# A change to a kernel

A Trainium2 kernel in Tile. Each change is traced through the code before it is run; then its result is given, and at the end why.

## The inputs

From the reference program:

~~~python
D_MODEL = 1024
BATCH = 1
SEQ = 1024
DEPTH = 1
N_HEADS_A = 4
HEAD_QK = 64
HEAD_V = 2 * HEAD_QK
ATTN_WIDTH = N_HEADS_A * HEAD_V
Q_BLOCK = 128
CONV_WIDTH = 512
CONV_KERNEL = 31
Q_COLS = N_HEADS_A * 2 * HEAD_QK
K_COLS = N_HEADS_A * 2 * HEAD_QK
V_COLS = ATTN_WIDTH
GLU_COLS = 2 * CONV_WIDTH
GATE_COLS = 2 * D_MODEL
IN_COLS = Q_COLS + K_COLS + V_COLS + GLU_COLS + GATE_COLS
D_FF = ((8 * D_MODEL + 3 * 256 - 1) // (3 * 256)) * 256
N_BUCKETS = 32
MAX_EXACT = 16
MAX_DISTANCE = 128
EPS = 1e-6
NEG_INF = -1e30
kernel_name = 'hybrid_diffattn_conformer_adaln_block'
_first_inputs = setup_inputs
_narrow_inputs = setup_inputs
~~~

The reference program's inputs, by name, type and shape:

~~~text
x: float32 [1, 1024, 1024]
c: float32 [1, 1024]
w_ada: float32 [1, 1024, 6144]
b_ada: float32 [1, 6144]
norm1_g: float32 [1, 1024]
norm2_g: float32 [1, 1024]
final_g: float32 [1024]
w_in: float32 [1, 1024, 4608]
lambda_q1: float32 [1, 64]
lambda_k1: float32 [1, 64]
lambda_q2: float32 [1, 64]
lambda_k2: float32 [1, 64]
rel_bias: float32 [32, 4]
attn_sub_g: float32 [1, 128]
w_o_attn: float32 [1, 512, 1024]
conv_w: float32 [1, 31, 512]
conv_b: float32 [1, 512]
conv_ln_g: float32 [1, 512]
conv_ln_b: float32 [1, 512]
w_o_conv: float32 [1, 512, 1024]
b_o_conv: float32 [1, 1024]
w_out: float32 [1, 1024, 1024]
w_ffn_in: float32 [1, 1024, 5632]
w_ffn_out: float32 [1, 2816, 1024]
~~~

## The kernel

This version passes the check below.

~~~python
import math
from contextlib import ExitStack
import concourse.bass as bass
import concourse.tile as tile
from concourse import mybir
from concourse.masks import make_identity
from concourse._compat import with_exitstack
F32 = mybir.dt.float32
F32R = mybir.dt.float32r
AF = mybir.ActivationFunctionType
ALU = mybir.AluOpType
AX = mybir.AxisListType
P = 128
S = 1024
D = 1024
KD = D // P
H = 4
DQ = 64
CONV = 31
NCV = 4
DFF = 2816
NFF = DFF // P
EPS = 1e-6
LAM_INIT = 0.8 - 0.6 * math.exp(0.0)
N_BUCKETS = 32
HB = 512
NSLOT = 32
NXS = 8
E2A = 500
NAD = 5
NCA = 1
AO = 1
CN = 7
AP = 7000
AW = 0
AA = 2
AG = 1
CVB = 512
A_MAX = 2.0 ** 64 * (1.0 - 2.0 ** -24)
SQ_MAX = 2.0 ** 118 * (1.0 - 2.0 ** -20)
O_BADA = 0
O_N1G = 48
O_N2G = 56
O_FG = 64
O_CB = 72
O_LNG = 76
O_LNB = 80
O_BOC = 84
O_SUBG = 92
O_CW = 93
N_VEC = O_CW + NCV * CONV
@with_exitstack
def tile_hybrid_block(ctx: ExitStack, tc: tile.TileContext, xT, vecs, cvec, lamv, relb, bsel, bmask, jrev,
                      w_ada, w_v, w_in, w_oa, w_oc, w_out, w_fi, w_fo, outT):
    nc = tc.nc
    V, A, T, G = nc.vector, nc.scalar, nc.tensor, nc.gpsimd
    const = ctx.enter_context(tc.tile_pool(name="const", bufs=1))
    wp = ctx.enter_context(tc.tile_pool(name="wp", bufs=2))
    tp = ctx.enter_context(tc.tile_pool(name="tp", bufs=4))
    sp = ctx.enter_context(tc.tile_pool(name="sp", bufs=NSLOT))
    dp = ctx.enter_context(tc.tile_pool(name="dp", bufs=1, space=bass.MemoryType.DRAM))
    def slot(name, dt=F32):
        return sp.tile([P, S], dt, tag="s4", name=name)
    def t2(name, dt=F32):
        return tp.tile([P, HB], dt, tag="t2", name=name)
    def table(name, after):
        with tc.issue_after(after.ins):
            return A.preload_act_table_set(name)
    def ln_exp_table(after):
        return table("natural_log_exp_and_others", after)
    def hf_sl(hf):
        return slice(hf * HB, (hf + 1) * HB)
    def split_hi(dst, src, scale=1.0):
        return A.activation(dst, src, AF.Copy, scale=scale)
    def split(hi, lo, src):
        split_hi(hi, src)
        V.tensor_tensor(out=lo, in0=src, in1=hi.bitcast(F32), op=ALU.subtract)
    def load_w(src, n, name):
        raw = wp.tile([P, D], F32, tag="wraw", name=f"wr_{name}")
        hi = wp.tile([P, D], F32R, tag="whi", name=f"wh_{name}")
        lo = wp.tile([P, D], F32R, tag="wlo", name=f"wl_{name}")
        nc.sync.dma_start(raw[:, :n], src)
        split(hi[:, :n], lo[:, :n], raw[:, :n])
        return hi, lo
    def mm3(out, sh, sl, mh, ml, start, stop):
        T.matmul(out, sh, mh, start=start, stop=False)
        T.matmul(out, sh, ml, start=False, stop=False)
        T.matmul(out, sl, mh, start=False, stop=stop)
    def gemm_half(ps, w, acts, hf):
        n = len(acts)
        for k, (ah, al) in enumerate(acts):
            ks = slice(k * P, (k + 1) * P)
            mm3(ps, w[0][:, ks], w[1][:, ks], ah[:, hf_sl(hf)], al[:, hf_sl(hf)], k == 0, k == n - 1)
    def sum_squares(st, m, src, n=KD):
        sq = t2("sq")
        last = A.activation(sq, src, AF.Square)
        if m == 0:
            sum_squares.acc = sq
        elif m < n - 1:
            V.tensor_tensor(out=sum_squares.acc, in0=sum_squares.acc, in1=sq, op=ALU.add)
        if m >= n - 2:
            T.matmul(st, ones, sq if m == n - 1 else sum_squares.acc, start=(m == n - 2), stop=(m == n - 1))
        return last
    def rstd_from(pss, scale, after=None):
        if after is not None:
            table("natural_log", after)
        rs = []
        for ps in pss:
            r = t2("rstd")
            rs.append(r)
            lns = A.activation(r, ps, AF.Ln, bias=eps, scale=scale)
        with tc.issue_after(lns.ins):
            for r in rs:
                A.activation(r, r, AF.Exp, scale=-0.5)
        return rs
    def col(g, k):
        return cols[:, g * KD + k:g * KD + k + 1]
    def ada_sum(g, k, ch):
        i = g * KD + k
        part = tp.tile([P, 1], F32, tag="part", name="part", bufs=4)
        for j, (acc, init) in enumerate(((col(g, k), bada[:, i:i + 1]), (part, 0.0))):
            js = hf_sl(j)
            V.tensor_tensor_reduce(out=ch[:, js], in0=ch[:, js], in1=crow[:, js], scale=1.0, scalar=init,
                                   op0=ALU.mult, op1=ALU.add, accum_out=acc)
        if g in (1, 4):
            og = (O_N1G if g == 1 else O_N2G) + k
            V.scalar_tensor_tensor(out=col(g, k), in0=col(g, k), scalar=part, in1=vec[:, og:og + 1], op0=ALU.add,
                                   op1=ALU.mult)
        else:
            V.tensor_tensor(out=col(g, k), in0=col(g, k), in1=part, op=ALU.add)
    ada_todo = [(g, k) for g in (2, 4, 3, 5) for k in range(KD)]
    def ada_step(pool, bufs):
        if ada_todo:
            g, k = ada_todo.pop(0)
            prio = tc.cur_priority
            tc.cur_priority = prio + AP
            ch = pool.tile([P, D], F32, tag="ada1", name="ada1", bufs=bufs)
            nc.sync.dma_start(ch, w_ada[g, k])
            ada_sum(g, k, ch)
            tc.cur_priority = prio
    def conv_fill(p):
        prio = tc.cur_priority
        tc.cur_priority = prio + 6000
        cv.append(slot(f"cv{p}"))
        cw = O_CW + p * CONV
        for a in range(0, S, CVB):
            out = cv[p]
            V.tensor_scalar(out=out[:, a:a + CVB], in0=u[p][:, a:a + CVB], scalar1=vec[:, cw + CONV - 1:cw + CONV],
                            scalar2=vec[:, O_CB + p:O_CB + p + 1], op0=ALU.mult, op1=ALU.add)
            for s in range(1, CONV):
                lo = max(a, s)
                V.scalar_tensor_tensor(out=out[:, lo:a + CVB], in0=u[p][:, lo - s:a + CVB - s],
                                       scalar=vec[:, cw + CONV - 1 - s:cw + CONV - s], in1=out[:, lo:a + CVB],
                                       op0=ALU.mult, op1=ALU.add)
        tc.cur_priority = prio
    vec = const.tile([P, N_VEC], F32, name="vec")
    nc.sync.dma_start(vec, vecs)
    ident = const.tile([P, P], F32, name="ident")
    ones = const.tile([P, P], F32, name="ones")
    G.memset(ones, 1.0)
    make_identity(nc, ident)
    eps = const.tile([P, 1], F32, name="eps")
    G.memset(eps, EPS)
    eps64 = const.tile([P, 1], F32, name="eps64")
    G.memset(eps64, EPS * 2.0 ** -64)
    heps = const.tile([P, 1], F32, name="heps")
    G.memset(heps, EPS * 2.0 ** -3)
    crow = const.tile([P, D], F32, name="crow")
    nc.sync.dma_start(crow, cvec.partition_broadcast(P))
    silu_c = A.activation(crow, crow, AF.Silu)
    ln_exp_table(silu_c)
    bada = const.tile([P, 6 * KD], F32, name="bada")
    V.tensor_copy(bada, vec[:, O_BADA:O_BADA + 6 * KD])
    for g in (1, 4):
        V.tensor_scalar(out=bada[:, g * KD:(g + 1) * KD], in0=bada[:, g * KD:(g + 1) * KD], scalar1=1.0, scalar2=None,
                        op0=ALU.add)
    cols = const.tile([P, 6 * KD], F32, name="cols")
    hhi = [slot(f"hhi{k}", F32R) for k in range(KD)]
    hlo = [slot(f"hlo{k}", F32R) for k in range(KD)]
    hacts = list(zip(hhi, hlo))
    vf = []
    aT = []
    u = []
    cv = []
    with tc.tile_pool(name="psS", bufs=2, space=bass.MemoryType.PSUM) as psS, \
            tc.tile_pool(name="psG", bufs=2, space=bass.MemoryType.PSUM) as psG, \
            tc.tile_pool(name="psT", bufs=2, space=bass.MemoryType.PSUM) as psT:
        def bankT(name):
            return psT.tile([P, HB], F32, tag="T", name=name)
        def bankG(name):
            return psG.tile([P, HB], F32, tag="G", name=name)
        def rms_stat(get):
            ps = bankT("stat")
            for k in range(KD):
                sq = t2("sq")
                A.activation(sq, get(k), AF.Square)
                T.matmul(ps, ones, sq, start=(k == 0), stop=(k == KD - 1))
            return rstd_from([ps], 1.0 / D)[0]
        def make_h(k, hf, xf, rstd, eng):
            hs = hf_sl(hf)
            eng.tensor_tensor(out=xf, in0=xf, in1=rstd, op=ALU.mult)
            A.activation(xf, xf, AF.Identity, bias=col(0, k), scale=col(1, k))
            split(hhi[k][:, hs], hlo[k][:, hs], xf)
        def qk_tiles(h):
            return ([slot(f"qp{h}{j}", F32R) for j in range(2)], [slot(f"kd{h}{j}", F32R) for j in range(2)],
                    slot(f"kl{h}", F32R))
        def rows(j):
            return slice(j * DQ, (j + 1) * DQ)
        def evac_q(ps, qk, hf):
            hs = hf_sl(hf)
            for j in range(2):
                q = qk[0][j]
                split_hi(q[rows(j), hs], ps[rows(j)], -0.125)
                V.scalar_tensor_tensor(out=q[rows(1 - j), hs], in0=ps[rows(j)], scalar=-0.125,
                                       in1=q.bitcast(F32)[rows(j), hs], op0=ALU.mult, op1=ALU.subtract)
        def evac_k(ps, qk, hf):
            hs = hf_sl(hf)
            for j in range(2):
                kd = qk[1][j]
                split_hi(kd[rows(j), hs], ps[rows(j)])
                split_hi(kd[rows(1 - j), hs], ps[rows(j)])
                V.tensor_tensor(out=qk[2][rows(j), hs], in0=ps[rows(j)], in1=kd.bitcast(F32)[rows(j), hs],
                                op=ALU.subtract)
        def evac_v(ps, t):
            for h in range(H):
                split_hi(vf[h][:, t * P:(t + 1) * P], ps[:, h * P:(h + 1) * P])
        with tc.tile_pool(name="st", bufs=2) as st:
            def xtile(k, hf):
                t = st.tile([P, HB], F32, tag="xs", name=f"xs{k}", bufs=8)
                nc.sync.dma_start(t, xT[k][:, hf_sl(hf)])
                return t
            def ada_load():
                k = len(adas)
                adas.append([])
                for g in range(2):
                    ch = st.tile([P, D], F32, tag="ada", name="adac", bufs=NAD)
                    nc.sync.dma_start(ch, w_ada[g, k])
                    adas[k].append(ch)
            def wv_load():
                k = len(wvh)
                wl = slot(f"wvl{k}", F32R)
                wh = slot(f"wvh{k}", F32R)
                wr = wp.tile([P, D], F32, tag="wraw", name="wvr")
                nc.sync.dma_start(wr.rearrange("p (a n) -> p a n", a=2), w_v[k:k + 2].rearrange("a p n -> p a n"))
                split(wh, wl, wr)
                wvh.extend([wh[:, 0:HB], wh[:, HB:S]])
                wvl.extend([wl[:, 0:HB], wl[:, HB:S]])
            warm = bankT("warm")
            for _ in range(20):
                T.matmul(warm[:, 0:P], ones, ones, start=True, stop=True)
            adas, wvh, wvl = [], [], []
            ada_load()
            xs = [xtile(k, 0) for k in range(KD)]
            wv_load()
            ada_load()
            ada_load()
            qk = qk_tiles(0)
            rstd0 = rms_stat(lambda k: xs[k])
            xs1 = []
            wqk = []
            for k in range(KD):
                for g in range(2):
                    ada_sum(g, k, adas[k][g])
                make_h(k, 0, xs[k], rstd0, G)
                if k == 0:
                    vps = [psS.tile([P, S], F32, tag="S", name="vacc") for _ in range(2)]
                    wqk = [load_w(w_in[j * H], D, f"qk0{j}") for j in range(2)]
                    gps = [bankG("g0q"), bankG("g0k")]
                ks = slice(k * P, (k + 1) * P)
                for t in range(4):
                    tcs = slice(t * P, (t + 1) * P)
                    mm3(vps[t // 2][:, hf_sl(t % 2)], hhi[k][:, tcs], hlo[k][:, tcs], wvh[k], wvl[k],
                        k == 0, k == KD - 1)
                for j, w in enumerate(wqk):
                    mm3(gps[j], w[0][:, ks], w[1][:, ks], hhi[k][:, 0:HB], hlo[k][:, 0:HB], k == 0, k == KD - 1)
                if k % 2 == 1 and k < KD - 1:
                    wv_load()
                if k + 3 < KD:
                    ada_load()
                xs1.append(xtile(k, 1))
            vf.extend(slot(f"vf{h}") for h in range(H))
            rstd1 = rms_stat(lambda k: xs1[k])
            for t in range(4):
                evac_v(vps[t // 2][:, hf_sl(t % 2)], t)
            evac_q(gps[0], qk, 0)
            evac_k(gps[1], qk, 0)
            for k in range(KD):
                make_h(k, 1, xs1[k], rstd1, V)
            gps = [bankG("g1q"), bankG("g1k")]
            vps = [psS.tile([P, S], F32, tag="S", name="vacc") for _ in range(2)]
            for k in range(KD):
                ks = slice(k * P, (k + 1) * P)
                for j, w in enumerate(wqk):
                    mm3(gps[j], w[0][:, ks], w[1][:, ks], hhi[k][:, HB:S], hlo[k][:, HB:S], k == 0, k == KD - 1)
                for t in range(4, 8):
                    tcs = slice(t * P, (t + 1) * P)
                    mm3(vps[t // 2 - 2][:, hf_sl(t % 2)], hhi[k][:, tcs], hlo[k][:, tcs], wvh[k], wvl[k],
                        k == 0, k == KD - 1)
            evac_q(gps[0], qk, 1)
            evac_k(gps[1], qk, 1)
            for t in range(4, 8):
                evac_v(vps[t // 2 - 2][:, hf_sl(t % 2)], t)
        ax = ctx.enter_context(ExitStack())
        wt = ax.enter_context(tc.tile_pool(name="wt", bufs=8))
        Bw = wt.tile([P, H, 2 * P], F32, name="Bw", tag="Bw", bufs=1)
        nlam = const.tile([P, 1], F32, name="nlam")
        g08 = const.tile([P, 1], F32, name="g08")
        lt = t2("lt")[:, 0:4 * DQ].rearrange("p (a n) -> p a n", a=4)
        nc.sync.dma_start(lt, lamv.partition_broadcast(P))
        le = tp.tile([P, 2], F32, tag="le", name="le", bufs=1)
        for j in range(2):
            V.tensor_tensor(out=lt[:, 2 * j, :], in0=lt[:, 2 * j, :], in1=lt[:, 2 * j + 1, :], op=ALU.mult)
            V.tensor_reduce(out=le[:, j:j + 1], in_=lt[:, 2 * j, :], axis=AX.X, op=ALU.add)
        A.activation(le, le, AF.Exp)
        V.tensor_tensor(out=nlam, in0=le[:, 0:1], in1=le[:, 1:2], op=ALU.subtract)
        V.tensor_scalar(out=nlam, in0=nlam, scalar1=LAM_INIT, scalar2=-1.0, op0=ALU.add, op1=ALU.mult)
        V.tensor_scalar(out=g08, in0=vec[:, O_SUBG:O_SUBG + 1], scalar1=(1.0 - LAM_INIT) * 2.0 ** -32, scalar2=None,
                        op0=ALU.mult)
        rb = tp.tile([N_BUCKETS, H], F32, tag="rb", name="rb", bufs=1)
        nc.sync.dma_start(rb, relb)
        bs = t2("bs")
        nc.sync.dma_start(bs[:N_BUCKETS, 0:384], bsel)
        bm = t2("bm")
        nc.sync.dma_start(bm[:H, 0:384], bmask)
        bps = bankT("bps")
        T.matmul(bps[:H, 0:384], rb, bs[:N_BUCKETS, 0:384], start=True, stop=True)
        V.tensor_tensor(out=bm[:H, 0:384], in0=bps[:H, 0:384], in1=bm[:H, 0:384], op=ALU.add)
        brow = dp.tile([H, 384], F32, name="brow")
        nc.sync.dma_start(brow, bm[:H, 0:384])
        jr = t2("jr")
        nc.sync.dma_start(jr[:, 0:P], jrev)
        for hp in range(0, H, 2):
            hk = t2("hk")
            for j in range(2):
                r0 = brow[hp + j:hp + j + 1, 0:256]
                nc.sync.dma_start(hk[:, j * 2 * P:(j + 1) * 2 * P],
                                  bass.AP(tensor=r0.tensor, offset=r0.offset, ap=[[1, P], [1, 2 * P]]))
            hps = bankT("hps")
            T.matmul(hps, jr[:, 0:P], hk, start=True, stop=True)
            V.tensor_copy(Bw[:, hp:hp + 2, :].rearrange("p a n -> p (a n)"), hps)
        def gemm_qk(h):
            qk = qk_tiles(h)
            for j, ev in ((1, evac_k), (0, evac_q)):
                w = load_w(w_in[j * H + h], D, f"qk{h}{j}")
                for hf in range(2):
                    ps = bankG("gqk")
                    gemm_half(ps, w, hacts, hf)
                    ev(ps, qk, hf)
            return qk
        def softmax_block(h, i, qk):
            n = (i + 1) * P
            qs = slice(i * P, (i + 1) * P)
            mn = tp.tile([P, 4], F32, tag="mn", name="mn", bufs=4)
            ls = tp.tile([P, 2], F32, tag="ls", name="ls", bufs=4)
            w0 = max(0, i - 1) * P
            bw = Bw[:, h, :] if i >= 1 else Bw[:, h, P:2 * P]
            def scores(j, ps):
                q, kd, kl = qk[0][j], qk[1][j], qk[2]
                for c0 in range(0, n, HB):
                    cs = slice(c0, min(n, c0 + HB))
                    T.matmul(ps[:, cs], q[:, qs], kd[:, cs], start=True, stop=False)
                    T.matmul(ps[:, cs], q[rows(j), qs], kl[rows(j), cs], start=False, stop=True)
            def softmax(j, ps, e):
                init = mn[:, 2 + j:3 + j] if i >= 2 else 3.0e38
                V.tensor_tensor_reduce(out=ps[:, w0:n], in0=ps[:, w0:n], in1=bw, scale=1.0, scalar=init,
                                       op0=ALU.add, op1=ALU.min, accum_out=mn[:, j:j + 1])
                return A.activation(e[:, :n], ps[:, :n], AF.Exp, bias=mn[:, j:j + 1], scale=-1.0,
                                    accum_out=ls[:, j:j + 1])
            if n <= HB:
                pt = psS.tile([P, S], F32, tag="S", name="sc")
                et = wt.tile([P, S], F32, tag="e", name="e", bufs=4)
                pss = [pt[:, hf_sl(j)] for j in range(2)]
                es = [et[:, hf_sl(j)] for j in range(2)]
                for j in range(2):
                    scores(j, pss[j])
                if i >= 2:
                    V.tensor_reduce(out=mn[:, 2:4], in_=pt.rearrange("p (j n) -> p j n", j=2)[:, :, 0:w0], axis=AX.X,
                                    op=ALU.min)
                for j in range(2):
                    last = softmax(j, pss[j], es[j])
            else:
                es = []
                for j in range(2):
                    ps = psS.tile([P, S], F32, tag="S", name="sc")
                    scores(j, ps)
                    V.tensor_reduce(out=mn[:, 2 + j:3 + j], in_=ps[:, 0:w0], axis=AX.X, op=ALU.min)
                    e = wt.tile([P, S], F32, tag="e", name="e", bufs=4)
                    last = softmax(j, ps, e)
                    es.append(e)
            V.reciprocal(ls, ls)
            if n >= E2A:
                V.tensor_tensor(out=ls[:, 1:2], in0=ls[:, 1:2], in1=nlam, op=ALU.mult)
                last = A.activation(es[1][:, :n], es[1][:, :n], AF.Copy, scale=ls[:, 1:2])
            else:
                V.tensor_scalar(out=es[1][:, :n], in0=es[1][:, :n], scalar1=ls[:, 1:2], scalar2=nlam, op0=ALU.mult,
                                op1=ALU.mult)
            V.scalar_tensor_tensor(out=es[0][:, :n], in0=es[0][:, :n], scalar=ls[:, 0:1], in1=es[1][:, :n],
                                   op0=ALU.mult, op1=ALU.add)
            return es[0], last
        def av_pair(h, jp, ws, vh, vl):
            tiles = []
            for t in range(jp + 1):
                last = t == jp
                wps = bankT("wps")
                for kb in (2 * t, 2 * t + 1):
                    for qi in range(2):
                        if kb > 2 * jp + qi:
                            continue
                        c0 = (kb - 2 * t) * 2 * P + qi * P
                        if last and kb == 2 * jp + 1:
                            c0 = 2 * P
                        T.transpose(wps[:, c0:c0 + P], ws[qi][:, kb * P:(kb + 1) * P], ident)
                n = 3 * P if last else 4 * P
                th = wt.tile([P, HB], F32R, tag="wt", name="wth")
                tl = wt.tile([P, HB], F32R, tag="wt", name="wtl")
                split(th[:, :n], tl[:, :n], wps[:, :n])
                tiles.append((th, tl))
            av = bankT("av")
            nkb = 2 * jp + 2
            for kb in range(nkb):
                th, tl = tiles[kb // 2]
                ks = slice(kb * P, (kb + 1) * P)
                if kb == nkb - 1:
                    o, cs = av[:, P:2 * P], slice(2 * P, 3 * P)
                else:
                    o, cs = av[:, 0:2 * P], slice((kb % 2) * 2 * P, (kb % 2) * 2 * P + 2 * P)
                mm3(o, vh[:, ks], vl[:, ks], th[:, cs], tl[:, cs], kb == 0, kb == nkb - 1)
            V.tensor_scalar(out=aT[h][:, jp * 2 * P:(jp + 1) * 2 * P], in0=av[:, 0:2 * P], scalar1=A_MAX, scalar2=-A_MAX,
                            op0=ALU.min, op1=ALU.max)
        def a_norm(h, hf):
            hs = hf_sl(hf)
            af = aT[h][:, hs]
            sq = t2("asq")
            A.activation(sq, af, AF.Square, scale=2.0 ** -5)
            ps = bankT("astat")
            T.matmul(ps, ones, sq, start=True, stop=True)
            sc = 2.0 ** (10 - 7 - 64)
            r = t2("arstd")
            A.activation(r, ps, AF.Ln, bias=eps64, scale=sc)
            A.activation(r, r, AF.Exp, scale=-0.5)
            last = A.activation(sq, r, AF.Square)
            V.scalar_tensor_tensor(out=sq, in0=ps, scalar=heps, in1=sq, op0=ALU.add, op1=ALU.mult)
            A.activation(sq, sq, AF.Copy, bias=1.5, scale=-0.5 * sc)
            V.tensor_tensor(out=r, in0=r, in1=sq, op=ALU.mult)
            V.scalar_tensor_tensor(out=r, in0=ps, scalar=SQ_MAX, in1=r, op0=ALU.is_lt, op1=ALU.mult)
            V.scalar_tensor_tensor(out=af, in0=af, scalar=g08, in1=r, op0=ALU.mult, op1=ALU.mult)
            return last
        def glu(p):
            ut = slot(f"u{p}")
            gt = slot(f"gt{p}")
            u.append(ut)
            for i, t in ((0, ut), (1, gt)):
                w = load_w(w_in[2 * H + NCV * i + p], D, f"gl{p}{i}")
                for hf in range(2):
                    ps = bankG("gl")
                    gemm_half(ps, w, hacts, hf)
                    A.activation(t[:, hf_sl(hf)], ps, AF.Copy)
            return gt
        for h in range(H):
            aT.append(slot(f"a{h}"))
            vh = slot(f"vh{h}", F32R)
            vl = slot(f"vl{h}", F32R)
            split(vh, vl, vf[h])
            for jp in range(3, -1, -1):
                ws = [softmax_block(h, 2 * jp + qi, qk) for qi in range(2)]
                av_pair(h, jp, [w for w, _ in ws], vh, vl)
                if AA >= 4 or AA > jp:
                    ada_step(wt, 1)
                if jp == 2:
                    a_norm(h, 1)
                elif jp == 0:
                    last = a_norm(h, 0)
            gt = glu(h)
            with tc.issue_after(last.ins):
                sig = A.activation(gt, gt, AF.Sigmoid)
            if h < H - 1:
                ln_exp_table(sig)
            V.tensor_tensor(out=u[h], in0=u[h], in1=gt, op=ALU.mult)
            if h < NCA:
                conv_fill(h)
            if h < H - 1:
                qk = gemm_qk(h + 1)
        ax.close()
    with tc.tile_pool(name="ps2", bufs=6, space=bass.MemoryType.PSUM) as ps2, \
            tc.tile_pool(name="ps3", bufs=2, space=bass.MemoryType.PSUM) as ps3, \
            tc.tile_pool(name="sx", bufs=NXS) as sx:
        def xslot(name, dt=F32):
            return sx.tile([P, S], dt, tag="x4", name=name)
        def bank(name):
            return ps2.tile([P, HB], F32, tag="B", name=name)
        def bank3(name):
            return ps3.tile([P, HB], F32, tag="C", name=name)
        aacts = []
        for h in range(H):
            th = slot(f"ah{h}", F32R)
            tl = slot(f"al{h}", F32R)
            split(th, tl, aT[h])
            aacts.append((th, tl))
        for p in range(NCA, NCV):
            conv_fill(p)
        cacts = []
        def conv_norm():
            mus = []
            for hf in range(2):
                hs = hf_sl(hf)
                ps = bank3("mu")
                for p in range(NCV):
                    T.matmul(ps, ones, cv[p][:, hs], start=(p == 0), stop=(p == NCV - 1))
                mu = t2("mu")
                A.activation(mu, ps, AF.Copy, scale=1.0 / (NCV * P))
                mus.append(mu)
            pvs = []
            for hf in range(2):
                hs = hf_sl(hf)
                pv = bank3("var")
                for p in range(NCV):
                    cf = cv[p][:, hs]
                    V.tensor_tensor(out=cf, in0=cf, in1=mus[hf], op=ALU.subtract)
                    sq = t2("csq")
                    last = A.activation(sq, cf, AF.Square)
                    T.matmul(pv, ones, sq, start=(p == 0), stop=(p == NCV - 1))
                pvs.append(pv)
            rs = rstd_from(pvs, 1.0 / (NCV * P), last)
            for p in range(NCV):
                ch, cl = slot(f"cvh{p}", F32R), slot(f"cvl{p}", F32R)
                cacts.append((ch, cl))
                for hf in range(2):
                    cf = cv[p][:, hf_sl(hf)]
                    V.tensor_tensor(out=cf, in0=cf, in1=rs[hf], op=ALU.mult)
                A.activation(cv[p], cv[p], AF.Silu, bias=vec[:, O_LNB + p:O_LNB + p + 1],
                             scale=vec[:, O_LNG + p:O_LNG + p + 1])
                split(ch, cl, cv[p])
        GA = 2 * H + 2 * NCV
        y = []
        for m in range(KD):
            yf = xslot(f"y{m}")
            y.append(yf)
            wg = load_w(w_in[GA + m], D, f"ga{m}")
            for hf in range(2):
                ps = bank("ga")
                gemm_half(ps, wg, hacts, hf)
                A.activation(yf[:, hf_sl(hf)], ps, AF.Sigmoid)
            wo = load_w(w_oa[m], HB, f"oa{m}")
            for hf in range(2):
                ps = bank("oa")
                gemm_half(ps, wo, aacts, hf)
                V.tensor_tensor(out=yf[:, hf_sl(hf)], in0=ps, in1=yf[:, hf_sl(hf)], op=ALU.mult)
        sgcs = []
        for m in range(KD):
            if m == CN:
                conv_norm()
            wg = load_w(w_in[GA + KD + m], D, f"gc{m}")
            sg = slot(f"sgc{m}")
            sgcs.append(sg)
            for hf in range(2):
                ps = bank("gc")
                gemm_half(ps, wg, hacts, hf)
                A.activation(sg[:, hf_sl(hf)], ps, AF.Sigmoid)
                if AG:
                    ada_step(sx, 2)
        if CN == KD:
            conv_norm()
        yacts = []
        for m in range(KD):
            wo = load_w(w_oc[m], HB, f"oc{m}")
            yh = slot(f"yh{m}", F32R)
            yl = slot(f"yl{m}", F32R)
            yacts.append((yh, yl))
            if AO:
                ada_step(sx, 2)
            for hf in range(2):
                hs = hf_sl(hf)
                sg = sgcs[m][:, hs]
                ps = bank("oc")
                gemm_half(ps, wo, cacts, hf)
                V.scalar_tensor_tensor(out=sg, in0=ps, scalar=vec[:, O_BOC + m:O_BOC + m + 1],
                                       in1=sg, op0=ALU.add, op1=ALU.mult)
                V.tensor_tensor(out=sg, in0=y[m][:, hs], in1=sg, op=ALU.add)
                split(yh[:, hs], yl[:, hs], sg)
        x1 = [slot(f"x1_{m}") for m in range(KD)]
        h2hi = [slot(f"h2h{m}", F32R) for m in range(KD)]
        h2lo = [slot(f"h2l{m}", F32R) for m in range(KD)]
        for hf in range(2):
            hs = hf_sl(hf)
            st = bank3("st2")
            for m in range(KD):
                nc.sync.dma_start(x1[m][:, hs], xT[m][:, hs])
                w = load_w(w_out[m], D, f"wo{hf}{m}")
                if AW:
                    ada_step(sx, 2)
                ps = bank("wo")
                gemm_half(ps, w, yacts, hf)
                V.scalar_tensor_tensor(out=x1[m][:, hs], in0=ps, scalar=col(2, m), in1=x1[m][:, hs],
                                       op0=ALU.mult, op1=ALU.add)
                last = sum_squares(st, m, x1[m][:, hs])
            r = rstd_from([st], 1.0 / D, last)[0]
            for m in range(KD):
                lf = t2("h2f")
                V.tensor_tensor(out=lf, in0=x1[m][:, hs], in1=r, op=ALU.mult)
                A.activation(lf, lf, AF.Identity, bias=col(3, m), scale=col(4, m))
                split(h2hi[m][:, hs], h2lo[m][:, hs], lf)
        h2acts = [(h2hi[m], h2lo[m]) for m in range(KD)]
        GS = 4
        groups = [list(range(a, min(a + GS, NFF))) for a in range(0, NFF, GS)]
        for gi, grp in enumerate(groups):
            g_acts = []
            for f in grp:
                wg = load_w(w_fi[f], D, f"fg{f}")
                wu = load_w(w_fi[NFF + f], D, f"fu{f}")
                gh = slot(f"gh{f}", F32R)
                gl = slot(f"gl{f}", F32R)
                for hf in range(2):
                    hs = hf_sl(hf)
                    ada_step(sx, 2)
                    pg = bank("fg")
                    gemm_half(pg, wg, h2acts, hf)
                    sg = t2("fsg")
                    A.activation(sg, pg, AF.Silu)
                    pu = bank("fu")
                    gemm_half(pu, wu, h2acts, hf)
                    lf = t2("gf")
                    V.tensor_tensor(out=lf, in0=pu, in1=sg, op=ALU.mult)
                    split(gh[:, hs], gl[:, hs], lf)
                g_acts.append((gh, gl))
            n = len(grp)
            last = gi == len(groups) - 1
            if not last:
                for m in range(KD):
                    w = load_w(w_fo[m][:, grp[0] * P:(grp[0] + n) * P], n * P, f"fo{gi}{m}")
                    for hf in range(2):
                        hs = hf_sl(hf)
                        ps = bank("fo")
                        gemm_half(ps, w, g_acts, hf)
                        V.scalar_tensor_tensor(out=x1[m][:, hs], in0=ps, scalar=col(5, m), in1=x1[m][:, hs],
                                               op0=ALU.mult, op1=ALU.add)
            else:
                wl = []
                for q in range(0, KD, S // (n * P)):
                    nm = S // (n * P)
                    lo = slot("fol", F32R)
                    hi = slot("foh", F32R)
                    raw = wp.tile([P, D], F32, tag="wraw", name="for")
                    nc.sync.dma_start(raw.rearrange("p (m c) -> p m c", m=nm),
                                      w_fo[q:q + nm, :, grp[0] * P:(grp[0] + n) * P].rearrange("m p c -> p m c"))
                    split(hi, lo, raw)
                    for i in range(nm):
                        wl.append((hi[:, i * n * P:(i + 1) * n * P], lo[:, i * n * P:(i + 1) * n * P]))
                for hf in range(2):
                    hs = hf_sl(hf)
                    stf = bank3("stf")
                    for m in range(KD):
                        ps = bank("fo")
                        gemm_half(ps, wl[m], g_acts, hf)
                        V.scalar_tensor_tensor(out=x1[m][:, hs], in0=ps, scalar=col(5, m), in1=x1[m][:, hs],
                                               op0=ALU.mult, op1=ALU.add)
                        last_sq = sum_squares(stf, m, x1[m][:, hs])
                    r = rstd_from([stf], 1.0 / D, last_sq)[0]
                    for m in range(KD):
                        V.scalar_tensor_tensor(out=x1[m][:, hs], in0=x1[m][:, hs], scalar=vec[:, O_FG + m:O_FG + m + 1],
                                               in1=r, op0=ALU.mult, op1=ALU.mult)
                        nc.sync.dma_start(outT[m][:, hs], x1[m][:, hs])
def _bias_consts():
    import numpy as np
    j = np.arange(384)
    dist = 255 - j
    n = np.maximum(dist, 0)
    large = 16 + (np.log(np.maximum(n, 1).astype(np.float32) / np.float32(16))
                  / np.float32(math.log(128 / 16)) * np.float32(16)).astype(np.int32)
    bucket = np.where(n < 16, n, np.minimum(large, N_BUCKETS - 1))
    sel = np.zeros((N_BUCKETS, 384), np.float32)
    for i in range(384):
        if dist[i] >= 0:
            sel[bucket[i], i] -= 1.0
            sel[N_BUCKETS - 1, i] += 1.0
    mask = np.where(dist < 0, np.float32(1e30), np.float32(0.0)).astype(np.float32)
    return sel, np.ascontiguousarray(np.broadcast_to(mask, (H, 384)))
def kernel(x, c, w_ada, b_ada, norm1_g, norm2_g, final_g, w_in, lambda_q1, lambda_k1, lambda_q2, lambda_k2,
           rel_bias, attn_sub_g, w_o_attn, conv_w, conv_b, conv_ln_g, conv_ln_b, w_o_conv, b_o_conv,
           w_out, w_ffn_in, w_ffn_out):
    import numpy as np
    import concourse.bacc as bacc
    from concourse.bass_utils import run_bass_kernel_spmd
    def slabs(w):
        k, n = w.shape
        return np.ascontiguousarray(np.transpose(w.reshape(k // P, P, n // P, P), (2, 1, 0, 3))).reshape(n // P, P, k)
    def vcol(v):
        return np.transpose(np.reshape(v, (-1, P)))
    asn = np.asarray
    x, c, w_ada, w_in = asn(x), asn(c), asn(w_ada), asn(w_in)
    xT = np.ascontiguousarray(np.transpose(x[0])).reshape(KD, P, S)
    cw = np.transpose(asn(conv_w)[0].reshape(CONV, NCV, P), (2, 1, 0)).reshape(P, NCV * CONV)
    vecs = np.ascontiguousarray(np.concatenate(
        [vcol(asn(b_ada)[0]), vcol(asn(norm1_g)[0]), vcol(asn(norm2_g)[0]), vcol(asn(final_g)), vcol(asn(conv_b)[0]),
         vcol(asn(conv_ln_g)[0]), vcol(asn(conv_ln_b)[0]), vcol(asn(b_o_conv)[0]), vcol(asn(attn_sub_g)[0]),
         cw], axis=1))
    lamv = np.ascontiguousarray(np.concatenate(
        [asn(lambda_q1)[0], asn(lambda_k1)[0], asn(lambda_q2)[0], asn(lambda_k2)[0]])).reshape(4, DQ)
    sel, mask = _bias_consts()
    wada = np.ascontiguousarray(np.transpose(w_ada[0])).reshape(6, KD, P, D)
    wv = np.ascontiguousarray(w_in[0][:, 1024:1536]).reshape(KD, P, HB)
    wi = slabs(np.concatenate([w_in[0][:, :1024], w_in[0][:, 1536:]], axis=1))
    named = [
        ("xT", xT), ("vecs", vecs), ("cvec", np.ascontiguousarray(c[0])), ("lamv", lamv), ("relb", np.ascontiguousarray(asn(rel_bias))),
        ("bsel", sel), ("bmask", mask), ("jrev", np.ascontiguousarray(np.eye(P, dtype=np.float32)[::-1])), ("w_ada", wada), ("w_v", wv), ("w_in", wi),
        ("w_oa", slabs(asn(w_o_attn)[0])), ("w_oc", slabs(asn(w_o_conv)[0])), ("w_out", slabs(asn(w_out)[0])),
        ("w_fi", slabs(asn(w_ffn_in)[0])), ("w_fo", slabs(asn(w_ffn_out)[0])),
    ]
    nc = bacc.Bacc("TRN2", target_bir_lowering=False, num_devices=1)
    arrays, args = {}, []
    for n, a in named:
        arrays[f"in_{n}"] = a
        args.append(nc.dram_tensor(f"in_{n}", a.shape, mybir.dt.from_np(a.dtype), kind="ExternalInput").ap())
    out = nc.dram_tensor("out_0_dram", (KD, P, S), F32, kind="ExternalOutput").ap()
    with tile.TileContext(nc) as tc:
        tile_hybrid_block(tc, *args, out)
    print("SCHED", tc.stats.sim_time_ns)
    r = run_bass_kernel_spmd(nc, [arrays], core_ids=[0])
    oT = r.results[0]["out_0_dram"]
    return np.ascontiguousarray(np.transpose(oT.reshape(D, S))).reshape(1, S, D)
~~~

## The check

Each version is built for the chip and then run in the instruction-level simulator with its race detector on. The run must end, and the outputs must be finite and agree with the reference within bounds. A version can fail by a data race, a semaphore race, a deadlock, NaN or inf, wrong values, a read of memory that it has not written, or a refusal by the build. The simulator fills memory that was never written with NaN and refuses most reads of bytes that still belong to an earlier tile. Tile gives a tile its slot at its first write; tiles of one tag take their slots in the order in which the code first writes them, while other ready work may be reordered; a deadlock over slots is found when the kernel is built.

## Change 1, to the kernel above

~~~diff
--- before.py
+++ after.py
@@ -29,13 +29,14 @@
 E2A = 500
 NAD = 5
 NCA = 1
+CVB = 512
+AA = 0
+AP = 7000
+AP2 = 0
 AO = 1
+AO2 = 2
+AW = 1
 CN = 7
-AP = 7000
-AW = 0
-AA = 2
-AG = 1
-CVB = 512
 A_MAX = 2.0 ** 64 * (1.0 - 2.0 ** -24)
 SQ_MAX = 2.0 ** 118 * (1.0 - 2.0 ** -20)
 O_BADA = 0
@@ -129,11 +130,11 @@
         else:
             V.tensor_tensor(out=col(g, k), in0=col(g, k), in1=part, op=ALU.add)
     ada_todo = [(g, k) for g in (2, 4, 3, 5) for k in range(KD)]
-    def ada_step(pool, bufs):
+    def ada_step(pool, bufs, low):
         if ada_todo:
             g, k = ada_todo.pop(0)
             prio = tc.cur_priority
-            tc.cur_priority = prio + AP
+            tc.cur_priority = prio + low
             ch = pool.tile([P, D], F32, tag="ada1", name="ada1", bufs=bufs)
             nc.sync.dma_start(ch, w_ada[g, k])
             ada_sum(g, k, ch)
@@ -464,8 +465,8 @@
             for jp in range(3, -1, -1):
                 ws = [softmax_block(h, 2 * jp + qi, qk) for qi in range(2)]
                 av_pair(h, jp, [w for w, _ in ws], vh, vl)
-                if AA >= 4 or AA > jp:
-                    ada_step(wt, 1)
+                if AA > jp:
+                    ada_step(wt, 1, AP)
                 if jp == 2:
                     a_norm(h, 1)
                 elif jp == 0:
@@ -556,18 +557,18 @@
                 ps = bank("gc")
                 gemm_half(ps, wg, hacts, hf)
                 A.activation(sg[:, hf_sl(hf)], ps, AF.Sigmoid)
-                if AG:
-                    ada_step(sx, 2)
         if CN == KD:
             conv_norm()
+        for _ in range(AO2):
+            ada_step(sx, 2, AP2)
         yacts = []
         for m in range(KD):
             wo = load_w(w_oc[m], HB, f"oc{m}")
             yh = slot(f"yh{m}", F32R)
             yl = slot(f"yl{m}", F32R)
             yacts.append((yh, yl))
-            if AO:
-                ada_step(sx, 2)
+            for _ in range(AO):
+                ada_step(sx, 2, AP2)
             for hf in range(2):
                 hs = hf_sl(hf)
                 sg = sgcs[m][:, hs]
@@ -586,8 +587,8 @@
             for m in range(KD):
                 nc.sync.dma_start(x1[m][:, hs], xT[m][:, hs])
                 w = load_w(w_out[m], D, f"wo{hf}{m}")
-                if AW:
-                    ada_step(sx, 2)
+                for _ in range(AW):
+                    ada_step(sx, 2, AP2)
                 ps = bank("wo")
                 gemm_half(ps, w, yacts, hf)
                 V.scalar_tensor_tensor(out=x1[m][:, hs], in0=ps, scalar=col(2, m), in1=x1[m][:, hs],
@@ -611,7 +612,7 @@
                 gl = slot(f"gl{f}", F32R)
                 for hf in range(2):
                     hs = hf_sl(hf)
-                    ada_step(sx, 2)
+                    ada_step(sx, 2, AP2)
                     pg = bank("fg")
                     gemm_half(pg, wg, h2acts, hf)
                     sg = t2("fsg")
~~~

### Trace

1. The diff, hunk by hunk.
   - Constants: `AA` goes from 2 to 0, `AW` from 0 to 1, `AG` is dropped, `AP2 = 0` and `AO2 = 2` are added. `AP`, `CVB`, `AO` and `CN` keep their values.
   - `ada_step(pool, bufs, low)`: the priority offset becomes an argument. It touches tag `ada1`, tile `part` and tile `cols`.
   - Attention loop: the guard becomes `AA > jp`, on pool `wt`.
   - `gc` loop: the `ada_step(sx, 2)` per half is removed. Two steps are added after `conv_norm`, before `yacts`.
   - `oc` loop: one step per `m`, now with `AP2`.
   - `w_out` loop: one step per `m` and `hf`, now active.
   - FFN loop: the same step per half, with `AP2`.

2. Names and arity. Does every call pass three arguments, and is `AG` still read? The calls are `ada_step(wt, 1, AP)`, two `ada_step(sx, 2, AP2)` around the `oc` code, one in `w_out` and one in the FFN. All pass three. The only reader of `AG` was `if AG:`, which is deleted. `AP2`, `AO2` and `AW` are module constants. This closes.

3. Attention loop. `AA > jp` with `AA = 0` and `jp` in 3, 2, 1, 0 is never true. No `ada1` tile is allocated from `wt`, so that pool only shrinks. Before the change, `AA = 2` admitted `jp` 1 and 0, giving 2 steps per head and 8 over four heads. Those 8 are now gone. The question carried forward is who writes those columns and when.

4. The work list. `ada_todo = [(g, k) for g in (2, 4, 3, 5) for k in range(KD)]` with `KD = 8` holds 32 entries:
   - indices 0 to 7: group 2
   - indices 8 to 15: group 4
   - indices 16 to 23: group 3
   - indices 24 to 31: group 5

   Each `ada_step` pops the front entry and `ada_sum` writes `col(g, k)`, which is one column of `cols`. Groups 0 and 1 are written by the direct `ada_sum(g, k, adas[k][g])` calls in the first phase. No other line writes `cols`: its allocation is `cols = const.tile([P, 6 * KD], F32, name="cols")` and there is no memset.

   In the old code the steps were 8 in attention, 16 in the `gc` loop (8 by 2 halves) and 8 in `oc`, so all 32 were done before `w_out`.

5. The new count up to `w_out`.
   - The `gc` loop gives 0.
   - `for _ in range(AO2)` gives 2, popping (2,0) and (2,1).
   - The `oc` loop gives 8: m=0 pops (2,2), m=5 pops (2,7), m=6 pops (4,0), m=7 pops (4,1).

   The total is 10. Is `col(2, m)` ready for `scalar=col(2, m)` in `w_out`? Group 2 is complete at index 7, so it is. This closes.

6. `w_out`, `hf = 0`, one step per `m`:
   - m=0 pops index 10, (4,2).
   - m=5 pops index 15, (4,7).
   - m=6 pops index 16, (3,0).
   - m=7 pops index 17, (3,1).

   The total is 18. The `m` loop then ends and, still in `hf = 0`, the code runs
   `A.activation(lf, lf, AF.Identity, bias=col(3, m), scale=col(4, m))` for m = 0 to 7.
   - Scale: group 4 is complete at index 15, so `col(4, 0..7)` is written.
   - Bias: only `col(3, 0)` and `col(3, 1)` exist. For m=2 the bias is column 3*8+2 = 26 of `cols`, which belongs to index 18.

   Index 18 is popped in `hf = 1`, m=0, after this activation in the code.

7. Could the scheduler place the write of column 26 before that read anyway? Tile derives its dependencies from the access history as the instructions are traced. The activation is traced first, so the later `ada_sum(3, 2, ch)` write is a write after read and must wait for it. `AP2 = 0` changes priority only and cannot reverse a dependency. So on every schedule the read comes first, for m = 2 to 7.

8. What do those bytes hold? `cols` is in the `bufs=1` pool `const`, opened for the whole kernel, so no earlier tile had the space. The bytes were never written, and the simulator holds NaN there. The Trainium skill's page on ScalarE activation tables gives x′ = fma(x, scale, bias), so a NaN bias makes x′ NaN in every element. It would go through `split` into `h2hi[2][:, 0:512]` and on into every FFN product of that half. The origin is the read of unwritten columns.

9. The remaining places. In `hf = 1` eight more steps pop indices 18 to 25: (3,2) to (3,7), then (5,0) and (5,1). By the `hf = 1` activations group 3 is complete, so that half reads written columns. The FFN's first group has 4 values of `f` by 2 halves, 8 steps, for the 6 left over: (5,2) to (5,7). The first `col(5, m)` read is in the `fo` code after that group, so group 5 is complete. After that `if ada_todo:` makes the calls empty.

10. The `ada1` buffers in `sx`. Could moving the steps block a slot? Tag `ada1` keeps `bufs=2` at 4 KiB each, and the maximum footprint is as before. Each `ch` is written by one DMA and released after two `tensor_tensor_reduce` calls, which depend on `crow`, `bada` and `part`, with the group 4 fold also reading `vec`. None waits on a later `ada1` tile. `part` has 4 slots and is consumed in the same `ada_sum`. No cycle arises from these.

11. Operands. The moved steps issue the same DMA and VectorE instructions on SBUF operands. `init` is either a [P, 1] column or 0.0, and no PSUM bank is involved. Nothing illegal is added.

12. Weighing. One fault was found and it holds on every schedule: 18 steps precede the first half's normalisation, which needs 24. The bias read of `cols` columns 26 to 31 meets memory that was never written. NaN downstream is the consequence of that read. The forecast is therefore a read of unwritten memory at the `hf = 0` `h2f` activation with m = 2, with the NaN class as the nearest alternative description.

Verdict before the run: it reads memory that it has not written, or goes out of bounds (chance of passing: 3 in 100).

### Result

The version read memory that it had not written, or went out of bounds.

~~~text
RuntimeError: Attempt to read data for sbuf tensor cols_92 (id: 14) accessed memory that's uninitialized
~~~

## Trying a fix

Step 6 found it. The message's `cols_92` is the tile `cols`, whose columns 26 to 31 hold `col(3, 2)` to `col(3, 7)`. With `AW = 1` only 18 steps precede the `hf = 0` normalisation; it needs 24. `AW = 2` supplies 26, near their readers.

~~~diff
--- before.py
+++ after.py
@@ -36,5 +36,5 @@
 AO = 1
 AO2 = 2
-AW = 1
+AW = 2
 CN = 7
 A_MAX = 2.0 ** 64 * (1.0 - 2.0 ** -24)
~~~

Ten steps precede `w_out`, so group 2 is complete. Two per `m` reach 26 in `hf = 0`; `(3, 7)`, index 23, is popped at m=6, before the `h2f` activations. The last six fall in `hf = 1`, before any `col(5, m)` read. Tag `ada1` keeps two slots and `part` four, and each step frees its own tile, so space and slot order should hold. A fault hidden behind the first remains a small risk. Chance of passing: 94 in 100.

The patched version passed the check.

The run confirms that 26 steps before the first half's normalisation are enough; the patched version was not run on a chip. The patch cures the fault. It gives up the six steps that change 1 left to the FFN: the list empties at `hf = 1`, m=2, so the FFN calls do nothing. `AO2 = 8` is another place, giving 8 + 8 + 8 = 24; no run tested it.

## Why change 1 failed

The deciding rule is that a column must be written by code traced before the code that reads it; it comes from the code's order, and the refused read agrees with it. Before change 1, 8 + 16 + 8 = 32 steps preceded `w_out`, which protected these reads.

A chip would compute wrong values too (not run): the bias would be whatever SBUF held, so six of the eight row blocks of the first half would be shifted wrongly.

The trace in hindsight. The forecast was right. Steps 5 and 6 decided it by their counts, and step 7 closed the way out by priority; all three hold. The result settles step 12's choice between the refused read and NaN downstream: the simulator refused the read itself. That column 26 was the one refused stays likely, as the message names only the tensor. No step rested on left-out lines. The trace named no second fault, and the pass of the patched version showed none.

To carry over. When work is dealt out of a list step by step and the calls are moved or thinned, count the steps traced before each read and compare with the index of the entry it needs. A priority setting cannot bring forward a write that is traced after the read.
